# A change to a kernel

A Trainium2 kernel in raw Bass. Each change is traced through the code before it is run; then its result is given, and at the end why.

## The inputs

From the reference program:

~~~python
D_MODEL = 2048
BATCH = 1
SEQ = 512
DEPTH = 1
DEC_BATCH = 1
DEC_SEQ = 64
PAST_LEN = 128
CHUNK = 64
N_META = 16
HEAD_DIM = 64
MIX_WIDTH = D_MODEL
FOX_WIDTH = MIX_WIDTH // 2
SWA_WIDTH = MIX_WIDTH - FOX_WIDTH
N_FOX_HEADS = FOX_WIDTH // HEAD_DIM
N_SWA_HEADS = SWA_WIDTH // HEAD_DIM
N_SWA_KV = N_SWA_HEADS // 4
SWA_GROUP = N_SWA_HEADS // N_SWA_KV
SWA_KV_WIDTH = N_SWA_KV * HEAD_DIM
WINDOW = 128
WINDOW_CHUNKS = WINDOW // CHUNK
N_BUCKETS = 32
MAX_DISTANCE = 128
Q_BLOCK = 128
ALPHA = (2 * DEPTH) ** 0.25
BETA = (8 * DEPTH) ** -0.25
LN_EPS = 1e-5
NEG = -1e30
SCALE = HEAD_DIM ** -0.5
SPLIT_SIZES = (FOX_WIDTH, FOX_WIDTH, FOX_WIDTH, FOX_WIDTH, N_FOX_HEADS,
               SWA_WIDTH, SWA_KV_WIDTH, SWA_KV_WIDTH, SWA_WIDTH)
IN_COLS = sum(SPLIT_SIZES)
kernel_name = "hybrid_fox_swa_streaming_step"
_drawn_inputs = setup_inputs
def setup_inputs(seed: int = 0) -> dict:
    key = jax.random.key(seed)
    ks = jax.random.split(key, 16)
    swa_len = min(WINDOW, PAST_LEN)
    f32 = jnp.float32
    return {
        "x_prompt": jax.random.normal(ks[0], (BATCH, SEQ, D_MODEL), f32),
        "x_sample": jax.random.normal(ks[1], (DEC_BATCH, DEC_SEQ, D_MODEL), f32),
        "cache_fox_k": jax.random.normal(ks[2], (DEPTH, DEC_BATCH, PAST_LEN, N_FOX_HEADS, HEAD_DIM), f32),
        "cache_fox_v": jax.random.normal(ks[3], (DEPTH, DEC_BATCH, PAST_LEN, N_FOX_HEADS, HEAD_DIM), f32),
        "cache_fox_logf": jax.nn.log_sigmoid(2.0 + jax.random.normal(ks[4], (DEPTH, DEC_BATCH, PAST_LEN, N_FOX_HEADS), f32)),
        "cache_swa_k": jax.random.normal(ks[5], (DEPTH, DEC_BATCH, swa_len, N_SWA_KV, HEAD_DIM), f32),
        "cache_swa_v": jax.random.normal(ks[6], (DEPTH, DEC_BATCH, swa_len, N_SWA_KV, HEAD_DIM), f32),
        "meta_tokens": jax.random.normal(ks[7], (N_META, D_MODEL), f32),
        "w_in": jax.random.normal(ks[8], (DEPTH, D_MODEL, IN_COLS), f32) * D_MODEL ** -0.5,
        "b_forget": 2.0 + 0.5 * jax.random.normal(ks[9], (DEPTH, N_FOX_HEADS), f32),
        "swa_sinks": 0.5 * jax.random.normal(ks[10], (DEPTH, N_SWA_HEADS), f32),
        "rel_bias": 0.1 * jax.random.normal(ks[11], (N_BUCKETS, N_SWA_HEADS), f32),
        "w_out": jax.random.normal(ks[12], (DEPTH, MIX_WIDTH, D_MODEL), f32) * (MIX_WIDTH ** -0.5 * BETA),
        "ln_g": 1.0 + 0.05 * jax.random.normal(ks[13], (DEPTH, D_MODEL), f32),
        "ln_b": 0.02 * jax.random.normal(ks[14], (DEPTH, D_MODEL), f32),
    }
def setup_inputs(seed=0):
    import zlib
    import numpy as np
    out = dict(_drawn_inputs(seed))
    spreads = {}
    factors = {'cache_fox_k': 4.382,
     'cache_fox_v': 3.027,
     'cache_fox_logf': 8.0,
     'swa_sinks': 52.661,
     'rel_bias': 24.237,
     'ln_b': 2.793}
    for name, (base, spread) in spreads.items():
        noise = np.random.default_rng([zlib.crc32(name.encode()), seed]).standard_normal(out[name].shape)
        drawn = base * np.exp(spread * noise) if base else spread * noise
        out[name] = __import__('jax').numpy.asarray(drawn.astype(out[name].dtype))
    for name, factor in factors.items():
        out[name] = (out[name] * factor).astype(out[name].dtype)
    return out
~~~

## The kernel

This version passes the check below. Parts that the changes do not touch are left out, as marked.

~~~python
from contextlib import ExitStack
import numpy as np
import concourse.bass as bass
from concourse import mybir
F32 = mybir.dt.float32
F32R = mybir.dt.float32r
ALU = mybir.AluOpType
ACT = mybir.ActivationFunctionType
AX = mybir.AxisListType.X
P = 128
D_MODEL = 2048
SEQ, DEC_SEQ, PAST, N_META = 512, 64, 128, 16
HD, CHUNK = 64, 64
N_HEADS = 16
WINDOW = 128
N_BUCKETS, MAX_DISTANCE = 32, 128
SCALE = HD ** -0.5
ALPHA = 2.0 ** 0.25
LN_EPS = 1e-5
NEG = -1e30
KO = D_MODEL // P
TOK = N_META + SEQ + DEC_SEQ
NQ = SEQ + DEC_SEQ
NEW = N_META + SEQ
C_LEN = NEW + PAST + DEC_SEQ
C_SAMPLE = NEW
KEYS = NEW + DEC_SEQ + PAST
FOX_PAIRS = SWA_PAIRS = N_HEADS // 2
PAIRS = FOX_PAIRS + SWA_PAIRS
KV_SETS = FOX_PAIRS + 2
PROJ_TILES = 4 * FOX_PAIRS + 2 * 2 + 2 * SWA_PAIRS
NT = D_MODEL // 512
OUT_TILES = 4 * NT
W_TILES = PROJ_TILES + OUT_TILES
W_LEN = KO * P
X_CUTS = [0, 1, 2, 4, 6, 8, 10, 12, 14, 16]
X_PARTS = len(X_CUTS) - 1
MT = 5
NORM_CUTS = 4
REL = 384
SLOTS = 2
STEPS = 8
CACHED_AT = 3 * STEPS + 2
SUMS_AT = 2 * STEPS + 2
GATES_TURNED_AT = 3 * STEPS + 3
GROUPS = 4
OUT_STEPS = KO * MT // GROUPS
TILE_STEPS = OUT_STEPS // 4
QTILE = [3, 2, 1, 0, 4]
V_NEW, V_CACHE = 5, 6
def t5_bucket(rel):
    half, exact = N_BUCKETS // 2, N_BUCKETS // 4
    n = abs(rel)
    if n >= exact:
        j = 0
        while j < half - exact - 1 and n * n >= exact * exact * 2 ** (j + 1):
            j += 1
        n = exact + j
    return n + (half if rel > 0 else 0)
def bias_runs():
    buckets = [t5_bucket(i - 255) for i in range(REL)]
    cuts = [0] + [i for i in range(1, REL) if buckets[i] != buckets[i - 1]] + [REL]
    return [(a, b, buckets[a]) for a, b in zip(cuts, cuts[1:])]
class Values:
    META, NEW_KEYS, CACHED = 0, 5, 6
    @staticmethod
    def blocks():
        return ([(0, N_META)] + [(N_META + P * j, P) for j in range(3)], [(N_META + 3 * P, P), (NEW, DEC_SEQ)])
    @staticmethod
    def copies():
        return (P, 1, 3, 0, 1), (P, 4, 1, 1, 0), (DEC_SEQ, V_NEW, 1, 1, 1)
class Fox(Values):
    PIECES = 6
    @staticmethod
    def base(g):
        return 6 * g
    @staticmethod
    def first(i):
        return i + 1 if i else 0
    @staticmethod
    def keys(tile):
        return N_META + P * (tile + 1) if tile < 4 else PAST + DEC_SEQ
    @staticmethod
    def score_pieces(tile):
        return [(0, 272), (272, 528)] if tile == 3 else [(0, Fox.keys(tile))]
    @staticmethod
    def turned_blocks(tile):
        if tile == 4:
            return [(0, V_NEW), (DEC_SEQ, V_CACHE)]
        return [(N_META + P * j, j + 1) for j in range(tile + 1)]
    @staticmethod
    def meta(tile):
        return tile < 4
class Swa(Values):
    PIECES = 5
    @staticmethod
    def base(g):
        return 5 * g + FOX_PAIRS
    @staticmethod
    def first(i):
        return i
    @staticmethod
    def keys(tile):
        return {0: N_META + P, 4: PAST + DEC_SEQ}.get(tile, 2 * P)
    @staticmethod
    def score_pieces(tile):
        return [(0, Swa.keys(tile))]
    @staticmethod
    def turned_blocks(tile):
        if tile == 4:
            return [(0, V_NEW), (DEC_SEQ, V_CACHE)]
        if tile == 0:
            return [(N_META, 1)]
        return [(0, tile), (P, tile + 1)]
    @staticmethod
    def meta(tile):
        return tile == 0
    @staticmethod
    def bias_parts(tile):
        if tile == 4:
            return [(0, DEC_SEQ, PAST), (DEC_SEQ, PAST, 0)]
        return [(0, Swa.keys(tile), 2 * P - Swa.keys(tile))]
class Stretch:
    def __init__(self, tiles, n0, own=None, pair=None, kv=None, kind=None, g=None, kvs=None,
# ... lines 125 to 135 left out
        value = [x + 5 if final else min(x + 7, self.steps - 1) for x in score]
        self.score_at, self.turn_at, self.value_at = score, turn, value
        self.out_at = None if kind is None or keep else value[-1] + 2
        self.before_at = 0 if final else 2
# ... lines 140 to 144 left out
    def at(self, plan, s):
        return [i for i in range(5) if self.kind and plan[i] == s]
    def bank(self, k, h):
        return 2 + h if self.first and k == 1 else h
    def score_out(self, ps, head, piece, n):
        return ps[:, 5, 2 * P * head:2 * P * head + n] if self.final else ps[:, 2 + head + 2 * piece, 0:n]
    def scores_of_both(self, ps, a, b):
        if self.final:
            return ps[:, 5, :].rearrange("p (h n) -> p h n", h=2)[:, :, a:b]
        return ps[:, 2:4, a:b]
    def turn_out(self, ps, head, j):
        if self.final:
            return ps[:, 6, (2 * head + j) * P:(2 * head + j + 1) * P]
        return ps[:, 4 + head, j * P:(j + 1) * P]
    def turned_of_both(self, ps, n):
        both = ps[:, 6, :].rearrange("p (h n) -> p h n", h=2) if self.final else ps[:, 4:6, :]
        return both[:, :, 0:n * P].rearrange("p h (b q) -> p h b q", q=P)
    def turn_meta_out(self, ps, n):
        if self.final:
            return ps[0:2 * N_META, 6, n * P:(n + 1) * P]
        if n == 4:
            return ps[0:2 * N_META, 7, P:2 * P]
        return ps[0:2 * N_META, 4, n * P:(n + 1) * P]
    @staticmethod
    def value_bank_before(tile):
        return 6 if tile < 4 else 7
    def value_bank(self, tile):
        if self.final:
            return 7 if tile < 4 else 5
        return self.value_bank_before(tile)
def build(nc, xT, w_all, w_ff, b_f, lf_cache, k_cache, v_cache, sinks, rel, keep_k, keep_v,
          x_p, x_s, ln_g, ln_b, y_p, y_s, fkT, fvT, lf_out, skT, svT, kept_k, kept_v):
    ctx = ExitStack()
    with ctx:
        place = [(nc.sbuf_base + 63) // 64 * 64]
        def sb(name, shape, dt, at=None):
            size = int(np.prod(shape[1:])) * 4
            if at is None:
                at = place[0]
                place[0] += (size + 31) // 32 * 32
            return nc.alloc_sbuf_tensor_at(name, shape, dt, offset=at)
        def sem(name):
            return ctx.enter_context(nc.semaphore(name))
# ... lines 188 to 191 left out
        LOW = SEQ + 2 * DEC_SEQ
# ... lines 193 to 216 left out
        v_nat = sb("v_nat", [P, 7, P], F32)
        tb = sb("tb", [P, SLOTS, 2, N_META + SEQ], F32)
        tb_meta = sb("tb_meta", [P, SLOTS, 2 * N_META], F32)
        pts = [sb("pt0", [P, 2, 4, P], F32), sb("pt1", [P, 2, 3, P], F32)]
        cbc_at = place[0]
        cbc = sb("cbc", [P, 2, C_LEN], F32)
        bias = sb("bias", [P, 2, 2 * P], F32, at=cbc_at)
        ident = sb("ident", [P, P], F32)
        causal = sb("causal", [P, P], F32, at=spare_at + 2688)
        assert place[0] <= nc.sbuf_usable_end, place[0]
        neg_max, total, recip, sink_exp = (small[:, 6 * i:6 * i + 6].rearrange("p (a b) -> p a b", b=2)
                                           for i in range(4))
        sink_pair, neg_sink, own_meta = (small[:, 24 + 2 * i:26 + 2 * i] for i in range(3))
        wff_parts = sb("wff_parts", [P, KO, 3, N_HEADS], F32R, at=cbc_at + TOK * 4)
        wff = pts[1][:, 0, 0:2, :].rearrange("p a (b c) -> p (a b) c", c=N_HEADS)
        bias_rows, relT, lfc = pts[0][0:16, 0, 0:3, :], pts[0][0:16, 1, 0, 0:32], pts[0][0:16, 1, 1, :]
        bias_rows = bias_rows.rearrange("p a b -> p (a b)")
        gates_at = stage_at + PAIRS // 2 * TOK * 4
        gate_terms = sb("gate_terms", [N_HEADS, 5, TOK], F32, at=gates_at)
        z, e, u1, wk, az = (gate_terms[:, i, :] for i in range(5))
        cT = sb("cT", [N_HEADS, C_LEN], F32, at=gates_at + 5 * TOK * 4)
        ones = cbc[0:16, 0, 0:TOK]
        lfT = kT[0:16, :]
        more_at, norm_at = attention_at, attention_at + 4 * 4 * W_LEN
        wh += [sb(f"wh{2 + i}", [P, W_LEN], F32R, at=more_at + 2 * i * 4 * W_LEN) for i in range(2)]
        wl += [sb(f"wl{2 + i}", [P, W_LEN], F32R, at=more_at + (2 * i + 1) * 4 * W_LEN) for i in range(2)]
        stats = sb("stats", [P, MT, NT, 6], F32, at=norm_at)
        moments = sb("moments", [P, MT, 2], F32, at=norm_at + 512)
        rstd = sb("rstd", [P, 2, MT], F32, at=norm_at + 576)
        eps = sb("eps", [P, 1], F32, at=norm_at + 640)
        sample_high = sb("sample_high", [P, 512], F32, at=norm_at + 704)
        gain = sb("gain", [P, D_MODEL], F32, at=w_raw_at)
        shift = sb("shift", [P, D_MODEL], F32, at=w_raw_at + 4 * W_LEN)
        ps = ctx.enter_context(nc.psum_tensor("ps", [P, 8, 512], F32))
        T_BANK, O_BANK = 4, 6
        c_rows = nc.dram_tensor("c_rows", [N_HEADS, C_LEN], F32, kind="Internal").ap()
        rel_rows = nc.dram_tensor("rel_rows", [N_HEADS, REL], F32, kind="Internal").ap()
        rel_copies = nc.dram_tensor("rel_copies", [N_HEADS, P, REL], F32, kind="Internal").ap()
        x_loaded = [sem(f"x_loaded{i}") for i in range(X_PARTS)]
        wff_loaded, small_loaded = sem("wff_loaded"), sem("small_loaded")
        wff_high, wff_low = sem("wff_high"), sem("wff_low")
        w_part_loaded = [sem(f"w_part_loaded{i}") for i in range(6)]
        w_quarter_high, w_quarter_low = sem("w_quarter_high"), sem("w_quarter_low")
        w_loaded = [sem("w_loaded0"), sem("w_loaded1")]
        x_high, x_low = sem("x_high"), sem("x_low")
        w_high, w_low = sem("w_high"), sem("w_low")
        projected = [sem("projected0"), sem("projected1")]
        evacuated = [sem("evacuated0"), sem("evacuated1")]
        gates_joined = sem("gates_joined")
        gates_summed, gate_step, gate_exp = sem("gates_summed"), sem("gate_step"), sem("gate_exp")
        c_ready, c_stored, cq_turned, cq_ready = (sem(n) for n in ("c_ready", "c_stored", "cq_turned", "cq_ready"))
        lf_stored = sem("lf_stored")
        bias_made, bias_stored, bias_copied = sem("bias_made"), sem("bias_stored"), sem("bias_copied")
        constants, ones_made, own_made = sem("constants"), sem("ones_made"), sem("own_made")
        zeros, bias_masked = sem("zeros"), sem("bias_masked")
        row_terms_loaded = sem("row_terms_loaded")
        k_cached, v_cached = sem("k_cached"), sem("v_cached")
        q_high, k_high, k_doubled, k_split = (sem(n) for n in ("q_high", "k_high", "k_doubled", "k_split"))
        kc_high, kc_split = sem("kc_high"), sem("kc_split")
        k_stored, v_stored, kept_stored = sem("k_stored"), sem("v_stored"), sem("kept_stored")
        pair_terms = sem("pair_terms")
        silu_tanh = sem("silu_tanh")
        scored, score_read, masked, max_ready = sem("scored"), sem("score_read"), sem("masked"), sem("max_ready")
        max_raw, exp_done, sink_done, total_done, recip_done, scaled = (
            sem(n) for n in ("max_raw", "exp_done", "sink_done", "total_done", "recip_done", "scaled"))
        turned, turned_read = sem("turned"), sem("turned_read")
        valued, gated = sem("valued"), sem("gated")
        v_turned, v_ready = sem("v_turned"), sem("v_ready")
        mix_high, mix_low = sem("mix_high"), sem("mix_low")
        x_passed = sem("x_passed")
        rows_loaded, norm_loaded = [sem(f"rows_loaded{m}") for m in range(MT)], sem("norm_loaded")
        out_tile_done = sem("out_tile_done")
        out_summed, residual, stat_done = sem("out_summed"), sem("residual"), sem("stat_done")
        moments_ready, root_ready, rstd_ready, eps_ready, centred, normed = (
            sem(n) for n in ("moments_ready", "root_ready", "rstd_ready", "eps_ready", "centred", "normed"))
        sample_joined, sample_added = sem("sample_joined"), sem("sample_added")
        y_stored = sem("y_stored")
        pool_passed = sem("pool_passed")
        def whole(engine, run):
            run(Stretch("vgqk", 0, own=Fox, pair=0, kv=0, first=True))
            with engine.Fori(1, FOX_PAIRS) as g:
                run(Stretch("vgqk", 4 * g, own=Fox, pair=g, kv=g, kind=Fox, g=g - 1, kvs=g))
            for m in range(2):
                first, n0 = FOX_PAIRS + 4 * m, 4 * FOX_PAIRS + 10 * m
                run(Stretch("vgqk", n0, own=Swa, pair=first, kv=FOX_PAIRS + m, kind=Swa if m else Fox,
                            g=first - 1, kvs=FOX_PAIRS + m, turn_before=first - 2 if m else None, keep=True))
                with engine.Fori(first + 1, first + (4 if m == 0 else 3)) as g:
                    run(Stretch("gq", 2 * g + (n0 + 2 - 2 * first), own=Swa, pair=g, kind=Swa, g=g - 1,
                                kvs=FOX_PAIRS + m + 1, turn_before=g - 2, keep=True))
            run(Stretch("gq", PROJ_TILES - 2, own=Swa, pair=PAIRS - 1, kind=Swa, g=PAIRS - 2, kvs=KV_SETS,
                        turn_before=PAIRS - 3, keep=True, last=True))
            run(Stretch("", PROJ_TILES, kind=Swa, g=PAIRS - 1, kvs=KV_SETS, turn_before=PAIRS - 2, final=True))
        def span(kind_of_tile, h):
            if kind_of_tile in "kv":
                return h * (TOK // 2), TOK // 2
            return N_META + h * (NQ // 2), NQ // 2
        opening = [("x", 0), ("w", 0), ("w", 1), ("x", 1), ("x", 2), ("w", 2), ("w", 3), ("x", 3), ("x", 4), ("w", 4),
                   ("w", 5)] + [("x", i) for i in range(5, X_PARTS)]
        def x_part(i):
            return slice(X_CUTS[i], X_CUTS[i + 1])
        def w_part(i):
            first, n = ((0, 1), (1, 1), (2, 2))[i // 2]
            return i % 2, slice(first * (W_LEN // 4), (first + n) * (W_LEN // 4))
        def head_rows(head):
            return slice(HD * head, HD * head + HD)
        def out_split(weights, s):
            t, r = divmod(s, TILE_STEPS)
            if r in (1, 3):
                weights(PROJ_TILES + t + 1, (t + 1) % 2, r // 2, out_free(0, t + 1) if t else None)
        def out_free(nt, q, back=2):
            before, a = divmod(q - back, 4)
            return (out_summed, MT * (nt + before + 1)) if a == 3 else (out_tile_done, 3 * (nt + before) + a + 1)
        def mixed_at(s):
            last = PAIRS - 1
            return [k for k in range(1, PAIRS) if s == (k - 1 if k < last else 16)]
        last_order = [MT - 1, *range(MT - 1)]
        def last_bank(i):
            return (MT + i) % 8
        def norm_cut(i):
            return slice(i * (D_MODEL // NORM_CUTS), (i + 1) * (D_MODEL // NORM_CUTS))
        def row_range(m):
            return slice(0, P) if m < 4 else slice(P - DEC_SEQ, P)
# ... lines 339 to 352 left out
            def load_weights(n, slot, halves):
                sp.wait_ge(w_high, halves)
                sp.wait_ge(w_low, halves)
                sp.dma_start(w_raw[slot][:], w_all[bass.ds(n, 1)].rearrange("a p n -> p (a n)")
                             ).then_inc(w_loaded[slot], 16)
# ... lines 358 to 374 left out
        def _(pool):
            pool.dma_start(kept_k, keep_k).then_inc(kept_stored, 16)
            pool.dma_start(kept_v, keep_v).then_inc(kept_stored, 16)
            nc.gpsimd.memset(ident[:], 0.0).then_inc(constants, 1)
            nc.gpsimd.memset(causal[:], 0.0).then_inc(constants, 1)
            pool.wait_ge(constants, 2)
            nc.gpsimd.affine_select(out=ident[:], in_=ident[:], compare_op=ALU.not_equal, fill=1.0, base=0,
                                    pattern=[[-1, P]], channel_multiplier=1).then_inc(constants, 1)
            nc.gpsimd.affine_select(out=causal[:], in_=causal[:], compare_op=ALU.is_ge, fill=NEG, base=0,
                                    pattern=[[-1, P]], channel_multiplier=1).then_inc(constants, 1)
            nc.gpsimd.memset(q2[:, 2 * NQ:].bitcast(F32), 0.0).then_inc(zeros, 1)
            nc.gpsimd.memset(pt_meta[:], 0.0).then_inc(zeros, 1)
            nc.gpsimd.memset(v_nat[:, Values.META, :], 0.0).then_inc(zeros, 1)
            nc.gpsimd.memset(v_nat[:, V_NEW, :], 0.0).then_inc(zeros, 1)
            nc.gpsimd.memset(cq[:], 0.0).then_inc(zeros, 1)
            pool.wait_ge(constants, 4)
            pool.wait_ge(zeros, 5)
            nc.gpsimd.memset(k_low[HD:P, 0, :].bitcast(F32), 0.0).then_inc(zeros, 1)
            pool.wait_ge(zeros, 6)
            nc.gpsimd.memset(k_low[0:HD, 1, :].bitcast(F32), 0.0).then_inc(zeros, 1)
            pool.wait_ge(zeros, 7)
            nc.gpsimd.memset(own_meta, 1.0).then_inc(own_made, 1)
            pool.wait_ge(own_made, 1)
            nc.gpsimd.affine_select(out=own_meta, in_=own_meta, compare_op=ALU.is_ge, fill=0.0, base=0,
                                    pattern=[[-N_META, 2]], channel_multiplier=1).then_inc(own_made, 1)
            pool.wait_ge(own_made, 2)
            nc.gpsimd.affine_select(out=own_meta, in_=own_meta, compare_op=ALU.is_ge, fill=0.0, base=N_META - 1,
                                    pattern=[[N_META, 2]], channel_multiplier=-1).then_inc(own_made, 1)
            pool.wait_ge(own_made, 3)
            pool.wait_ge(bias_made, 1)
            pool.dma_start(rel_rows, bias_rows).then_inc(bias_stored, 16)
# ... lines 406 to 410 left out
            def load_bias(g):
                for i, (a, b, lo, hi) in enumerate(((0, CHUNK, 0, 3 * CHUNK), (CHUNK, P, CHUNK, 2 * P))):
                    base = rel_copies[bass.ds(2 * g - 2 * FOX_PAIRS, 2), a, P - 1 - a + lo:P - a + lo]
                    src = bass.AP(tensor=base.tensor, offset=base.offset,
                                  ap=[[REL - 1, b - a], [P * REL, 2], [1, hi - lo]])
                    pool.dma_start(bias[a:b, :, lo:hi], src).then_inc(row_terms_loaded, 16)
            def run(st):
# ... lines 418 to 430 left out
                if st.own is Fox:
# ... lines 432 to 435 left out
                    for head in range(2):
                        pool.dma_start(cbc[:, head, :], c_rows[bass.ds(2 * g + head, 1), :]
                                       .rearrange("a n -> (a n)").partition_broadcast(P)
                                       ).then_inc(row_terms_loaded, 16)
# ... lines 440 to 474 left out
        def _(act):
            def weights_high(n, slot, half, free=None):
                raw = slot % 2
                if half == 0:
                    act.wait_ge(w_loaded[raw], 8 * (n - raw))
                    if free is not None:
                        act.wait_ge(*free)
                a = half * (W_LEN // 2)
                nc.scalar.activation(wh[slot][:, a:a + W_LEN // 2], w_raw[raw][:, a:a + W_LEN // 2],
                                     ACT.Copy).then_inc(w_high, 1)
# ... lines 485 to 517 left out
            def cached_high(st):
                act.wait_ge(k_cached, 16 * st.kv + 16)
                for head in range(2):
                    for to in (head_rows(0), head_rows(1)):
                        ins = nc.scalar.activation(k2[to, head, TOK:], kc[head_rows(head), :], ACT.Copy)
                ins.then_inc(kc_high, 1)
            def probabilities(st, i):
                tile, n = QTILE[i], 5 * st.g + i + 1
                act.wait_ge(max_ready, n)
                for head in range(2):
                    t, nm = tb[:, i % SLOTS, head, 0:st.kind.keys(tile)], neg_max[:, i % 3, head:head + 1]
                    nc.scalar.activation(t, t, ACT.Exp, bias=nm, accum_out=total[:, i % 3, head:head + 1]
                                         ).then_inc(exp_done, 1)
                    if st.kind is Swa:
                        nc.scalar.activation(sink_exp[:, i % 3, head:head + 1], sink_pair[:, head:head + 1], ACT.Exp,
                                             bias=nm).then_inc(sink_done, 1)
            def keep_turned(st, i):
                tile, n = QTILE[i], len(st.kind.turned_blocks(QTILE[i]))
                if i >= 2:
                    act.wait_ge(valued, 5 * st.g + i - 1)
                act.wait_ge(turned, 5 * st.g + i + 1)
                ins = nc.scalar.activation(pts[i % 2][:, :, 0:n, :], st.turned_of_both(ps, n), ACT.Copy)
                if st.kind.meta(tile):
                    ins = nc.scalar.activation(pt_meta[0:2 * N_META, i % 2, :], st.turn_meta_out(ps, n), ACT.Copy)
                ins.then_inc(turned_read, 1)
            def opening_splits(st):
                act.wait_ge(wff_loaded, 16)
                nc.scalar.activation(wff_parts[:, :, 0, :], wff, ACT.Copy).then_inc(wff_high, 1)
                nc.scalar.activation(wff_parts[:, :, 1, :], wff, ACT.Copy).then_inc(wff_high, 1)
                for what, i in opening:
                    if what == "x":
                        act.wait_ge(x_loaded[i], 16)
                        nc.scalar.activation(xh[:, x_part(i), :], x_raw[:, x_part(i), :], ACT.Copy
                                             ).then_inc(x_high, 1)
                    else:
                        slot, a = w_part(i)
                        act.wait_ge(w_part_loaded[i], 16)
                        nc.scalar.activation(wh[slot][:, a], w_raw[slot][:, a], ACT.Copy
                                             ).then_inc(w_quarter_high if i < 2 else w_high, 1)
                gates()
                act.wait_ge(zeros, 7)
                weights_high(2, 0, 0, (projected[1], 1))
                evacuate(st, 0, 0)
                evacuate(st, 0, 1)
                weights_high(2, 0, 1)
                evacuate(st, 1, 0)
            def gates():
                act.wait_ge(gates_summed, 1)
                for h in range(2):
                    half = slice(h * (TOK // 2), (h + 1) * (TOK // 2))
                    ins = nc.scalar.activation(e[:, half], ps[32:48, O_BANK + h, 0:TOK // 2], ACT.Copy)
                ins.then_inc(gates_joined, 1)
                act.wait_ge(gate_step, 2)
                nc.scalar.activation(e, az, ACT.Exp, scale=-1.0).then_inc(gate_exp, 1)
                act.wait_ge(gate_step, 3)
                nc.scalar.activation(az, u1, ACT.Ln).then_inc(gate_exp, 1)
            def mixed_high(ko):
                act.wait_ge(gated, 2 * ko + 2)
                nc.scalar.activation(mix_parts[:, ko, 0:NQ], mixT[:, ko, 0:NQ], ACT.Copy).then_inc(mix_high, 1)
            def run(st):
                if st.first:
                    opening_splits(st)
                for s in range(st.begin, st.end + 1):
                    k, r = divmod(s, STEPS)
                    if r == 4 and k < len(st.tiles):
                        evacuate(st, k, 0)
                    if st.last and s == 15:
                        act.wait_ge(x_passed, 1)
                        mixed_high(0)
                    if r == 0 and 1 <= k <= len(st.tiles):
                        evacuate(st, k - 1, 1)
                    if k < len(st.tiles) and r in (1, 5):
                        n = st.n0 + k
                        weights_high(n + 1, (k + 1) % 2, r // 4,
                                     (projected[1], n))
                    for i in st.at(st.score_at, s - 1):
                        probabilities(st, i)
                    for i in st.at(st.turn_at, s - 1):
                        keep_turned(st, i)
                    if st.kv is not None and s == CACHED_AT:
                        cached_high(st)
                    if st.final:
                        out_split(weights_high, s)
                        for ko in mixed_at(s):
                            mixed_high(ko)
            whole(act, run)
            def join_sample(summed, bank):
                act.wait_ge(out_summed, summed)
                nc.scalar.activation(sample_high[P - DEC_SEQ:, :], ps[0:DEC_SEQ, bank, :], ACT.Copy
                                     ).then_inc(sample_joined, 1)
            act.wait_ge(k_stored, 16 * KV_SETS)
            act.wait_ge(v_stored, 16 * KV_SETS)
            with act.Fori(1, NT - 1) as nt:
                join_sample(MT * nt, MT - 1)
                for q in range(1, 5):
                    for half in range(2):
                        weights_high(PROJ_TILES + 4 * nt + q, q % 4, half, out_free(nt, q))
            for q in range(1, 4):
                for half in range(2):
                    weights_high(W_TILES - 4 + q, q, half, out_free(NT - 1, q, back=4))
            join_sample(MT * (NT - 1), MT - 1)
            act.wait_ge(eps_ready, 1)
            for i, m in enumerate(last_order):
                r = row_range(m)
                if i == 0:
                    act.wait_ge(residual, MT * (NT - 1))
                    join_sample(MT * (NT - 1) + 1, last_bank(i))
                act.wait_ge(moments_ready, i + 1)
                nc.scalar.activation(rstd[r, 0, m:m + 1], moments[r, m, 1:2], ACT.Sqrt,
                                     bias=eps[r, :]).then_inc(root_ready, 1)
        @block.vector
        def _(dve):
            def weights_low(n, slot, half, free=None):
                dve.wait_ge(w_high, 2 * n + half + 1)
                a = slice(half * (W_LEN // 2), (half + 1) * (W_LEN // 2))
                nc.vector.tensor_tensor(wl[slot][:, a], w_raw[slot % 2][:, a], wh[slot][:, a].bitcast(F32),
                                        ALU.subtract).then_inc(w_low, 1)
            def silu(st, k, h):
                dve.wait_ge(silu_tanh, 2 * st.pair + h + 1)
                nc.vector.scalar_tensor_tensor(out=at_pair(st.pair, h * (NQ // 2), NQ // 2), in0=g_tmp[:],
                                               scalar=1.0, in1=ps[:, st.bank(k, h), 0:NQ // 2], op0=ALU.add,
                                               op1=ALU.mult).then_inc(evacuated[h], 1)
            def low_parts(st, k, h):
                first, width = span(st.tiles[k], h)
                if st.tiles[k] == "q":
                    first -= N_META
                    for head in range(2):
# ... lines 645 to 655 left out
            def keys_low(keys, head, columns):
                r = head_rows(head)
                return nc.vector.tensor_tensor(k_low[r, head, columns], keys[r, :],
                                               k2[r, head, columns].bitcast(F32), ALU.subtract)
            def at_pair(g, first, width):
                return mixT[:, bass.ds(g, 1), first:first + width].rearrange("p a n -> p (a n)")
            def read_out(st, k, h):
                if st.tiles[k] == "g":
                    silu(st, k, h)
                elif st.tiles[k] in "qk":
                    low_parts(st, k, h)
            def pair_constants(st):
                if st.kind is Fox:
                    nc.vector.tensor_copy(cqp[:, 0:4, :], cq[:, 0:4, bass.ds(2 * st.g, 2)]).then_inc(pair_terms, 1)
                    nc.vector.tensor_copy(cqp[:, 4, :], cq[:, 4, bass.ds(2 * st.g, 2)]).then_inc(pair_terms, 1)
                else:
                    src = sink[:, bass.ds(2 * st.g - 2 * FOX_PAIRS, 2)]
                    nc.vector.tensor_copy(sink_pair, src).then_inc(pair_terms, 1)
                    nc.vector.tensor_scalar(neg_sink, src, -1.0, None, ALU.mult).then_inc(pair_terms, 1)
                dve.wait_ge(pair_terms, 2 * st.g + 2)
            def scores(st, i):
                tile, n = QTILE[i], 5 * st.g + i + 1
                rows_ = tb[:, i % SLOTS, :, :]
                keys = st.kind.keys(tile)
                base = st.kind.base(st.g) + st.kind.first(i)
# ... lines 681 to 685 left out
                for piece, (a, b) in enumerate(pieces):
                    dve.wait_ge(scored, base + piece + 1)
                    if st.kind is Fox:
                        c0 = a + (C_SAMPLE if tile == 4 else 0)
                        for head in range(2):
                            ins = nc.vector.scalar_tensor_tensor(
                                out=rows_[:, head, a:b], in0=st.score_out(ps, head, piece, b - a),
                                scalar=cqp[:, i, head:head + 1], in1=cbc[:, head, c0:c0 + b - a], op0=ALU.add,
                                op1=ALU.subtract)
                    else:
# ... lines 696 to 702 left out
                if st.kind is Fox:
# ... lines 704 to 707 left out
                    dve.wait_ge(masked, n)
                    nc.vector.tensor_reduce(nm, rows_[:, :, 0:keys], AX, ALU.max, negate=True).then_inc(max_ready, 1)
                else:
                    nc.vector.tensor_reduce(nm, rows_[:, :, 0:keys], AX, ALU.max, negate=True).then_inc(max_raw, 1)
                    dve.wait_ge(max_raw, n - 5 * FOX_PAIRS)
                    nc.vector.tensor_tensor(nm, nm, neg_sink, ALU.min).then_inc(max_ready, 1)
            def reciprocals(st, i):
                n = 5 * st.g + i + 1
                t, rc = total[:, i % 3, :], recip[:, i % 3, :]
                dve.wait_ge(exp_done, 2 * n)
                if st.kind is Swa:
                    dve.wait_ge(sink_done, 2 * n - 10 * FOX_PAIRS)
                    nc.vector.tensor_tensor(t, t, sink_exp[:, i % 3, :], ALU.add).then_inc(total_done, 1)
                    dve.wait_ge(total_done, n - 5 * FOX_PAIRS)
                nc.vector.reciprocal(rc, t).then_inc(recip_done, 1)
                dve.wait_ge(recip_done, n)
                first = 0
                if st.kind.meta(QTILE[i]):
                    first = N_META
                    nc.vector.tensor_tensor(tb_meta[:, i % SLOTS, :].rearrange("p (h n) -> p h n", h=2),
                                            tb[:, i % SLOTS, :, 0:N_META],
                                            rc.rearrange("p (h o) -> p h o", o=1).broadcast_to([P, 2, N_META]), ALU.mult)
                for head in range(2):
                    row = tb[:, i % SLOTS, head, first:st.kind.keys(QTILE[i])]
                    nc.vector.tensor_scalar(row, row, rc[:, head:head + 1], None, ALU.mult).then_inc(scaled, 1)
            def gate_heads(bank_of, g):
                for i, (tile, first, width) in enumerate(((0, 0, SEQ), (4, SEQ, DEC_SEQ))):
                    dve.wait_ge(valued, 5 * g + 4 + i)
                    m = at_pair(g, first, width)
                    nc.vector.scalar_tensor_tensor(out=m, in0=ps[:, bank_of(tile), 0:width], scalar=0.5, in1=m,
                                                   op0=ALU.mult, op1=ALU.mult).then_inc(gated, 1)
            def keep_values(st):
                dve.wait_ge(v_turned, 2 * st.kv + 1)
                mask = own_meta[0:2 * N_META, :].rearrange("p (h o) -> p h o", o=1).broadcast_to([2 * N_META, 2, HD])
                nc.vector.tensor_tensor(v_nat[0:2 * N_META, Values.META, :].rearrange("p (h c) -> p h c", h=2),
                                        ps[0:2 * N_META, T_BANK, 0:P].rearrange("p (h c) -> p h c", h=2), mask, ALU.mult
                                        ).then_inc(v_ready, 1)
                for rows_, b0, n, bank, j in Values.copies():
                    dve.wait_ge(v_turned, 2 * st.kv + bank + 1)
                    nc.vector.tensor_copy(v_nat[0:rows_, b0:b0 + n, :],
                                          ps[0:rows_, T_BANK + bank, j * P:(j + n) * P]
                                          .rearrange("p (b q) -> p b q", q=P)).then_inc(v_ready, 1)
            def bias_table():
                for a, b, bucket in bias_runs():
                    ins = nc.vector.tensor_copy(bias_rows[:, a:b],
                                                relT[:, bucket:bucket + 1].broadcast_to([16, b - a]))
                ins.then_inc(bias_made, 1)
            def opening_splits(st):
                nc.vector.memset(ones, 1.0).then_inc(ones_made, 1)
                dve.wait_ge(wff_high, 2)
                nc.vector.tensor_tensor(wff_parts[:, :, 2, :], wff, wff_parts[:, :, 0, :].bitcast(F32),
                                        ALU.subtract).then_inc(wff_low, 1)
                for what, i in opening:
                    if what == "x":
                        dve.wait_ge(x_high, i + 1)
                        nc.vector.tensor_tensor(xl[:, x_part(i), :], x_raw[:, x_part(i), :],
                                                xh[:, x_part(i), :].bitcast(F32), ALU.subtract).then_inc(x_low, 1)
                    else:
                        slot, a = w_part(i)
                        if i < 2:
                            dve.wait_ge(w_quarter_high, i + 1)
                        else:
                            dve.wait_ge(w_high, i - 1)
                        nc.vector.tensor_tensor(wl[slot][:, a], w_raw[slot][:, a], wh[slot][:, a].bitcast(F32),
                                                ALU.subtract).then_inc(w_quarter_low if i < 2 else w_low, 1)
                dve.wait_ge(small_loaded, 4 * 16)
                bias_table()
                dve.wait_ge(zeros, 7)
                dve.wait_ge(own_made, 3)
                gate_logs()
                weights_low(2, 0, 0)
                weights_low(2, 0, 1)
                silu(st, 1, 0)
            def gate_logs():
                dve.wait_ge(gates_joined, 1)
                for h in range(2):
                    half = slice(h * (TOK // 2), (h + 1) * (TOK // 2))
                    ins = nc.vector.scalar_tensor_tensor(
                        out=z[:, half], in0=ps[0:16, O_BANK + h, 0:TOK // 2], scalar=bf[:], in1=e[:, half],
                        op0=ALU.add, op1=ALU.add)
                ins.then_inc(gate_step, 1)
                dve.wait_ge(gate_step, 1)
                nc.vector.scalar_tensor_tensor(out=az, in0=z, scalar=-1.0, in1=z, op0=ALU.mult,
                                               op1=ALU.max).then_inc(gate_step, 1)
                dve.wait_ge(gate_exp, 1)
                nc.vector.tensor_scalar(u1, e, 1.0, None, ALU.add).then_inc(gate_step, 1)
                dve.wait_ge(gate_step, 3)
                nc.vector.tensor_scalar(wk, u1, -1.0, 1e-30, ALU.add, ALU.max).then_inc(gate_step, 1)
                dve.wait_ge(gate_step, 4)
                nc.vector.reciprocal(wk, wk).then_inc(gate_step, 1)
            def gate_sums():
                dve.wait_ge(gate_step, 5)
                dve.wait_ge(gate_exp, 2)
                nc.vector.scalar_tensor_tensor(out=wk, in0=az, scalar=1e-30, in1=wk, op0=ALU.max,
                                               op1=ALU.mult).then_inc(gate_step, 1)
                dve.wait_ge(gate_step, 6)
                nc.vector.scalar_tensor_tensor(out=wk, in0=wk, scalar=1.0, in1=e, op0=ALU.min,
# ... lines 805 to 808 left out
                dve.wait_ge(gate_step, 8)
                dve.wait_ge(ones_made, 1)
                for i, (out, src, start) in enumerate((
                        (cT[:, 0:NEW], lfT[:, 0:NEW], 0.0), (cT[:, TOK:], lfc, 0.0),
# ... lines 813 to 818 left out
            def keep_gates():
                dve.wait_ge(cq_turned, 1)
                nc.vector.tensor_copy(cq[:, 0:4, :], ps[:, O_BANK, 0:64].rearrange("p (a b) -> p a b", b=16)
                                      ).then_inc(cq_ready, 1)
                nc.vector.tensor_copy(cq[0:DEC_SEQ, 4, :], ps[0:DEC_SEQ, O_BANK, 64:80]).then_inc(cq_ready, 1)
                dve.wait_ge(cq_ready, 2)
            def mixed_low(ko):
                dve.wait_ge(mix_high, ko + 1)
                for to, first, last in ((LOW, 0, SEQ), (NQ, SEQ, NQ)):
                    ins = nc.vector.tensor_tensor(mix_parts[:, ko, to:to + last - first], mixT[:, ko, first:last],
                                                  mix_parts[:, ko, first:last].bitcast(F32), ALU.subtract)
                ins.then_inc(mix_low, 1)
# ... lines 831 to 870 left out
            def at_column_tile(m, nt):
                return rows[row_range(m), m, bass.ds(nt * 512, 512)]
# ... lines 873 to 885 left out
            def row_stats(nt, i, m):
                dve.wait_ge(residual, MT * nt + i + 1)
                out = stats[row_range(m), m, bass.ds(nt, 1), :].rearrange("p a b -> p (a b)")
                nc.vector.bn_stats(out, at_column_tile(m, nt)).then_inc(stat_done, 1)
            def split_low(t, slot):
                for half in range(2):
                    weights_low(PROJ_TILES + t, slot, half)
# ... lines 893 to 907 left out
            for i, m in enumerate(last_order):
                r = row_range(m)
                add_residual(NT - 1, i, m, last_bank(i))
                row_stats(NT - 1, i, m)
                dve.wait_ge(stat_done, MT * (NT - 1) + i + 1)
                nc.vector.bn_aggr(moments[r, m, :], stats[r, m, :, :].rearrange("p a b -> p (a b)")
                                  ).then_inc(moments_ready, 1)
                dve.wait_ge(norm_loaded, 32)
                dve.wait_ge(moments_ready, i + 1)
                for j in range(NORM_CUTS):
                    c = norm_cut(j)
                    nc.vector.scalar_tensor_tensor(out=rows[r, m, c], in0=rows[r, m, c], scalar=moments[r, m, 0:1],
                                                   in1=gain[r, c], op0=ALU.subtract,
                                                   op1=ALU.mult).then_inc(centred, 1)
                    if j == 0:
                        dve.wait_ge(root_ready, i + 1)
                        nc.vector.reciprocal(rstd[r, 1, m:m + 1], rstd[r, 0, m:m + 1]).then_inc(rstd_ready, 1)
                dve.wait_ge(rstd_ready, i + 1)
                for j in range(NORM_CUTS):
                    c = norm_cut(j)
                    dve.wait_ge(centred, NORM_CUTS * i + j + 1)
                    nc.vector.scalar_tensor_tensor(out=rows[r, m, c], in0=rows[r, m, c], scalar=rstd[r, 1, m:m + 1],
                                                   in1=shift[r, c], op0=ALU.mult, op1=ALU.add).then_inc(normed, 1)
        @block.tensor
        def _(pe):
            def project(st, k, h, quarter):
                n = st.n0 + k
                if quarter == 0:
                    pe.wait_ge(evacuated[h], 1 if st.first and k == 2 else n)
                if h == 0 and quarter % 2 == 0:
                    pe.wait_ge(w_low, 2 * n + quarter // 2 + 1)
                products(st, k, h, range(4 * quarter, 4 * quarter + 4))
            def products(st, k, h, chunks):
                first, width = span(st.tiles[k], h)
                for ko in chunks:
                    w = slice(ko * P, (ko + 1) * P)
                    for i, (a, b) in enumerate(((wh, xh), (wh, xl), (wl, xh))):
                        ins = nc.tensor.matmul(ps[:, st.bank(k, h), 0:width], a[k % 2][:, w],
                                               b[:, ko, first:first + width],
                                               start=(ko == 0 and i == 0), stop=(ko == KO - 1 and i == 2))
                    if ko == KO - 1:
                        ins.then_inc(projected[h], 1)
                    elif st.last and k == 1 and h == 1 and ko == 3:
                        ins.then_inc(x_passed, 1)
            def opening_products(st):
                def ahead(i):
                    if i > X_PARTS - 3:
                        return ()
                    return range(x_part(i).start, KO if i == X_PARTS - 3 else x_part(i).stop)
                pe.wait_ge(wff_low, 1)
                for i in range(X_PARTS):
                    pe.wait_ge(x_low, i + 1 if i < X_PARTS - 3 else X_PARTS)
                    if i == X_PARTS - 1:
                        pe.wait_ge(constants, 4)
                        pe.wait_ge(zeros, 7)
                    chunks = range(x_part(i).start, x_part(i).stop)
                    for ko in ahead(i):
                        w = wff_parts[:, ko, :, :].rearrange("p a b -> p (a b)")
                        for h in range(2):
                            half = slice(h * (TOK // 2), (h + 1) * (TOK // 2))
                            for x in (xh, xl):
                                ins = nc.tensor.matmul(ps[0:48, O_BANK + h, 0:TOK // 2], w, x[:, ko, half],
                                                       start=(ko == 0 and x is xh), stop=(ko == KO - 1 and x is xl))
                    if i == X_PARTS - 3:
                        ins.then_inc(gates_summed, 1)
                    for k in range(2):
                        if chunks.start == 0:
                            pe.wait_ge(w_quarter_low, k + 1)
                        elif chunks.start % 4 == 0 and chunks.start <= KO // 2:
                            pe.wait_ge(w_low, 2 * (chunks.start // 8) + k + 1)
                        if k == 0 or i < X_PARTS - 2:
                            for h in range(2):
                                products(st, k, h, chunks)
                for h in range(2):
                    products(st, 1, h, range(x_part(X_PARTS - 2).start, KO))
            def turn_gates():
                pe.wait_ge(c_ready, 3)
                for index in range(5):
                    tile = QTILE[index]
                    first, q = (N_META + P * tile, P) if tile < 4 else (NEW, DEC_SEQ)
                    ins = nc.tensor.transpose(ps[0:q, O_BANK, 16 * index:16 * index + 16], cT[:, first:first + q],
                                              ident[0:16, 0:16])
                ins.then_inc(cq_turned, 1)
            def score(st, i):
                tile = QTILE[i]
                if i == 0:
                    for h in range(2):
                        pe.wait_ge(evacuated[h], st.n0)
                if tile == 4:
                    pe.wait_ge(kc_split, st.kvs)
                    pieces = [(NEW, KEYS)]
                elif st.kind is Swa and tile:
                    pieces = [(N_META + P * (tile - 1), N_META + P * (tile + 1))]
                else:
                    pieces = st.kind.score_pieces(tile)
                for piece, (a, b) in enumerate(pieces):
                    p = st.kind.first(i) + piece
                    if piece:
# ... lines 1006 to 1008 left out
                    for head in range(2):
# ... lines 1010 to 1013 left out
                        out = st.score_out(ps, head, piece, b - a)
                        nc.tensor.matmul(out, queries, k2[:, head, a:b], start=True, stop=False)
                        ins = nc.tensor.matmul(out, queries, k_low[:, head, a:b], start=False, stop=True)
                    ins.then_inc(scored, 1)
            def turn(st, i):
# ... lines 1019 to 1026 left out
                for head in range(2):
                    pe.wait_ge(scaled, 2 * n + head + 1)
                    for j, (first, _) in enumerate(blocks):
                        ins = nc.tensor.transpose(st.turn_out(ps, head, j), tb[:, i % SLOTS, head, first:first + P],
                                                  ident[:])
                if st.kind.meta(tile):
                    ins = nc.tensor.transpose(st.turn_meta_out(ps, len(blocks)), tb_meta[:, i % SLOTS, :], ident[:])
                ins.then_inc(turned, 1)
            def values(st, i):
# ... lines 1036 to 1048 left out
                for j, (moving, block_) in enumerate(blocks):
                    for head in range(2):
                        ins = nc.tensor.matmul(ps[head_rows(head), st.value_bank(tile), first:first + q],
                                               v_nat[:, block_, HD * head:HD * head + HD], moving[:, head, 0:q],
                                               start=(j == 0), stop=(j == len(blocks) - 1))
                ins.then_inc(valued, 1)
            def turn_values(st):
                for h in range(2):
                    pe.wait_ge(evacuated[h], st.n0 + 1)
                if st.kind:
                    pe.wait_ge(turned_read, 5 * st.g + 5)
                    pe.wait_ge(gated, 2 * st.g + (0 if st.keep else 2))
                for bank, blocks in enumerate(Values.blocks()):
                    for j, (first, w) in enumerate(blocks):
                        src = v_twice[:] if w == N_META else vT[:, first:first + w]
                        ins = nc.tensor.transpose(ps[0:src.shape[1], T_BANK + bank, j * P:(j + 1) * P], src, ident[:])
                    ins.then_inc(v_turned, 1)
            def out_group(tile, slot, ko, m, bank):
# ... lines 1067 to 1074 left out
                for i, (a, b) in enumerate(products):
                    ins = nc.tensor.matmul(ps[:, bank, :], a, b[slot][:, w], start=(ko == 0 and i == 0),
                                           stop=(ko == KO - 1 and i == len(products) - 1))
                return ins
            def out_chunk_waits(t, ko):
                if ko % 2 == 0:
                    pe.wait_ge(w_low, 2 * PROJ_TILES + 2 * t + ko % 4 // 2 + 1)
                pe.wait_ge(mix_low, ko + 1)
# ... lines 1083 to 1099 left out
            def run(st):
                if st.first:
                    opening_products(st)
                for s in range(st.begin, st.end):
                    k, r = divmod(s, STEPS)
                    for i in st.at(st.value_at, s):
                        values(st, i)
                    for i in st.at(st.turn_at, s):
                        turn(st, i)
                    for i in st.at(st.score_at, s):
# ... lines 1110 to 1139 left out
def head_columns():
    fox = list(range(N_HEADS))
    group = N_HEADS // 4
    swa = [8 * m + group * e + p for m in range(2) for p in range(4) for e in range(2)]
    return fox, swa
def kernel(x_prompt, x_sample, cache_fox_k, cache_fox_v, cache_fox_logf, cache_swa_k, cache_swa_v,
# ... lines 1146 to 1153 left out
    def columns(first, heads):
        return np.concatenate([np.arange(first + HD * h, first + HD * h + HD) for h in heads])
# ... lines 1156 to 1175 left out
    def cached_keys(c):
        return c.transpose(1, 2, 0).reshape(-1, P, PAST)
    def cached_values(c):
        return c.reshape(PAST, -1, P).transpose(1, 0, 2)
# ... lines 1180 to 1203 left out
    for name, a in arrays.items():
        ins[f"in_{name}"] = np.ascontiguousarray(a)
        args[name] = nc.dram_tensor(f"in_{name}", a.shape, F32, kind="ExternalInput").ap()
    for name, shape in outputs.items():
        args[name] = nc.dram_tensor(f"out_{name}", shape, F32, kind="ExternalOutput").ap()
# ... lines 1209 to 1211 left out
    def split(a, heads):
        a = a.T.reshape(1, 1, TOK, heads, HD)
        return a[:, :, :NEW], a[:, :, NEW:]
# ... lines 1215 to 1226 left out
~~~

## The check

Each version is built for the chip and then run in the instruction-level simulator with its race detector on. The run must end, and the outputs must be finite and agree with the reference within bounds. A version can fail by a data race, a semaphore race, a deadlock, NaN or inf, wrong values, a read of memory that it has not written, or a refusal by the build. The simulator fills memory that was never written with NaN and refuses most reads of bytes that still belong to an earlier tile.

## Change 1, to the kernel above

~~~diff
--- before.py
+++ after.py
@@ -19,6 +19,7 @@
 LN_EPS = 1e-5
 NEG = -1e30
 KO = D_MODEL // P
+WARM = 6
 TOK = N_META + SEQ + DEC_SEQ
 NQ = SEQ + DEC_SEQ
 NEW = N_META + SEQ
@@ -267,7 +268,7 @@
         c_ready, c_stored, cq_turned, cq_ready = (sem(n) for n in ("c_ready", "c_stored", "cq_turned", "cq_ready"))
         lf_stored = sem("lf_stored")
         bias_made, bias_stored, bias_copied = sem("bias_made"), sem("bias_stored"), sem("bias_copied")
-        constants, ones_made, own_made = sem("constants"), sem("ones_made"), sem("own_made")
+        warm_ready, constants, ones_made, own_made = sem("warm_ready"), sem("constants"), sem("ones_made"), sem("own_made")
         zeros, bias_masked = sem("zeros"), sem("bias_masked")
         row_terms_loaded = sem("row_terms_loaded")
         k_cached, v_cached = sem("k_cached"), sem("v_cached")
@@ -590,10 +591,10 @@
                         n = st.n0 + k
                         weights_high(n + 1, (k + 1) % 2, r // 4,
                                      (projected[1], n))
+                    for i in st.at(st.turn_at, s - 1):
+                        keep_turned(st, i)
                     for i in st.at(st.score_at, s - 1):
                         probabilities(st, i)
-                    for i in st.at(st.turn_at, s - 1):
-                        keep_turned(st, i)
                     if st.kv is not None and s == CACHED_AT:
                         cached_high(st)
                     if st.final:
@@ -753,6 +754,7 @@
                                                 relT[:, bucket:bucket + 1].broadcast_to([16, b - a]))
                 ins.then_inc(bias_made, 1)
             def opening_splits(st):
+                nc.vector.memset(tb[:, 0, 0, 0:3 * P], 0.0).then_inc(warm_ready, 1)
                 nc.vector.memset(ones, 1.0).then_inc(ones_made, 1)
                 dve.wait_ge(wff_high, 2)
                 nc.vector.tensor_tensor(wff_parts[:, :, 2, :], wff, wff_parts[:, :, 0, :].bitcast(F32),
@@ -954,6 +956,9 @@
                     if i > X_PARTS - 3:
                         return ()
                     return range(x_part(i).start, KO if i == X_PARTS - 3 else x_part(i).stop)
+                pe.wait_ge(warm_ready, 1)
+                for _ in range(WARM):
+                    nc.tensor.matmul(ps[:, T_BANK, 0:2 * P], tb[:, 0, 0, 0:P], tb[:, 0, 0, P:3 * P], start=True, stop=True)
                 pe.wait_ge(wff_low, 1)
                 for i in range(X_PARTS):
                     pe.wait_ge(x_low, i + 1 if i < X_PARTS - 3 else X_PARTS)
~~~

### Trace

1. Hunks in order.
 - `WARM = 6`: a constant.
 - `warm_ready`: one more semaphore.
 - ACT `run`: `keep_turned` (reads PSUM 4/5 and, for a meta block with n == 4, 7; in the final stretch 6; writes `pts`, `pt_meta`) now precedes `probabilities` (writes `tb`, `total`, `sink_exp`).
 - DVE `opening_splits`: memset of `tb[:, 0, 0, 0:384]`, incrementing `warm_ready`.
 - PE `opening_products`: a wait on `warm_ready`, then six matmuls from `tb` into bank 4, columns 0..255.

2. Names and counts. `whole` runs the first stretch once, outside `Fori`, so `warm_ready` gets one increment and `pe.wait_ge(warm_ready, 1)` has one meeting. The printed semaphores number under the 256 on the core, of which some are reserved. `for _ in range(WARM)` binds a name local to `opening_products`.

3. Operand legality. The stationary operand is `tb[:, 0, 0, 0:P]`, 128 by 128 F32; the moving one is 128 by 256 F32. The output is 256 fp32, 1024 bytes, inside one 2 KiB bank. Plain F32 matmuls already exist in `values` with `v_nat` and `pts`. The third index of `tb` is head and the last has 528 columns, so 384 fits. Both operands are zero after the memset, giving finite products.

4. Does another opening write land in those `tb` bytes? `tb` is allocated without `at`, between `v_nat` and `tb_meta`. Printed overlays sit elsewhere: `wff` in `pts[1]`, `bias_rows`, `relT` and `lfc` in `pts[0]`, gate terms on the stage, `ones` and `wff_parts` on `cbc`. The lines placing `x_raw` are left out. The gate terms end at 18944+11840+2880 = 33664 bytes within the stage. The `wh2`/`wl2` overlay from `attention_at` is filled only by output weights, long after the warm reads.

5. Can the first real write of `tb` overtake the warm reads? `scores` on DVE does `dve.wait_ge(scored, base + piece + 1)`. `scored` comes from a PE matmul issued after all six warm ones, and the skill states that MATMULs start and complete in program order. The write therefore follows the reads. It also follows the memset, because PE passed `warm_ready` before reaching that score.

6. Bank 4. Opening projections use banks 0..3 (`bank` gives 0,1 for k=0 and 2,3 for k=1); gate products use 6 and 7. ACT and DVE reads in the opening touch 6, 7 and projection banks. Later bank 4 is written by PE transposes, and `keep_values` reads after `v_turned`. The skill's warning about `first_mm` clearing bits of another open group finds no open group in bank 4. Each warm matmul is complete in itself with start and stop, so repeats overwrite. No collision pair appears.

7. The ACT swap: can `keep_turned(i')` block where `probabilities(i)` did not? Both are for PE step s-1. PE's visible order there is values, turn, score. `turn(i')` precedes `score(i)`, so `turned` for i' never depends on exp of i. Could i equal i'? Then PE would turn before scoring the same tile and wait for `scaled` for ever, so turn is strictly later than score and exp(i') is already issued at an earlier ACT step.

8. The other wait: `act.wait_ge(valued, 5 * st.g + i - 1)`. For i'=0 and 1 it is absent. For i'=2, g=0 it wants 1, meaning tile index 0; for i'=4 it wants 3, meaning index 2. Values run at score+7 (clipped to steps-1), or score+5 in the final stretch. Could values(i'-2) sit behind turn(i), which now needs a later exp? Nonfinal turns share banks 4/5 and `pts` has two buffers, so another turn cannot safely reuse the bank before `keep_turned(i')` reads it. That needs values(i'-2) ahead. The exact `turn_at` list, `turn`'s waits and the DVE `run` order are left out, so this part stays partly open.

9. Data under the swap. `keep_turned(i')` writes `pts[i' % 2]`, whose last reader is values(i'-2), waited. `probabilities` touches `tb`, `total` and `sink_exp`, disjoint from it. At i'=0 the old `pts[0]` contents are ordered through `turned` <- `scaled` <- `scores(0)`, not through exp of a later tile. `reciprocals` counts `exp_done` to 2n and `sink_done` to 2n-80; neither sequence changes its internal order. `evacuate` and `weights_high` still come first in the step, so their place relative to both calls is kept.

10. Weighing. The riskiest new access is the warm read of `tb[:, 0, 0, 0:384]`; `pe.wait_ge(warm_ready, 1)` orders its write, and `scored` orders its overwrite. The leftover risk is a deadlock from the swapped ACT order through the unprinted schedule, which the PE order argues against. The forecast is a pass.

Verdict before the run: it passes the check (chance of passing: 90 in 100).

### Result

The version passed the check.

## Why change 1 passed

A near version read memory that it had not written, or went out of bounds:

~~~text
RuntimeError: Attempt to read data for sbuf tensor cbc_80 (id: 37) accessed memory that's potentially conflicting with
  - wff_parts_84 (line 186, 
~~~

From that version to this one:

~~~diff
--- before.py
+++ after.py
@@ -755,5 +755,5 @@
                 ins.then_inc(bias_made, 1)
             def opening_splits(st):
-                nc.vector.memset(cbc[:, 1, 0:4 * P], 0.0).then_inc(warm_ready, 1)
+                nc.vector.memset(tb[:, 0, 0, 0:3 * P], 0.0).then_inc(warm_ready, 1)
                 nc.vector.memset(ones, 1.0).then_inc(ones_made, 1)
                 dve.wait_ge(wff_high, 2)
@@ -959,5 +959,5 @@
                 pe.wait_ge(warm_ready, 1)
                 for _ in range(WARM):
-                    nc.tensor.matmul(ps[:, T_BANK, 0:2 * P], cbc[:, 1, 0:P], cbc[:, 1, P:3 * P], start=True, stop=True)
+                    nc.tensor.matmul(ps[:, T_BANK, 0:2 * P], tb[:, 0, 0, 0:P], tb[:, 0, 0, P:3 * P], start=True, stop=True)
                 pe.wait_ge(wff_low, 1)
                 for i in range(X_PARTS):
~~~

The easiest place to break was the choice of scratch for the warm matmuls. In the near version they read `cbc[:, 1, 0:3 * P]`. `cbc` holds two rows of 720 words, so that read covers bytes 2880 to 4416 from `cbc_at`. The memset there covered 2880 to 4928. `wff_parts` is placed `at=cbc_at + TOK * 4`, that is from 2368, for 3072 bytes, to 5440. Both ranges lie inside it. ACT fills `wff_parts` after only `act.wait_ge(wff_loaded, 16)`, with nothing ordering it against the memset or the PE reads. The message names exactly this pair, `cbc` and `wff_parts`.

This version uses `tb[:, 0, 0, 0:3 * P]`, 1536 bytes per partition allocated without `at`, on which no printed overlay is live during the opening. `pe.wait_ge(warm_ready, 1)` orders the memset before the matmuls. `dve.wait_ge(scored, base + piece + 1)` orders the first scores write after them, since matmuls complete in program order (the Trainium skill, TensorE page). The results go to bank 4, while the opening products use 0 to 3, 6 and 7. `turn_values` overwrites bank 4 later on PE, before `keep_values` reads it.

The ACT swap holds because PE issues turns before scores in a step, and `keep_turned` waits on `turned` and `valued`. The exact step lists are not printed.

On a chip. No chip run of this version is shown, and a pass in the simulator leaves that open.

The trace in hindsight. The forecast was right. Steps 4 and 5 decided it: no live overlay on `tb` in the opening, and `scored` before the overwrite. Step 4 placed `wff_parts` on `cbc`, the very overlap that broke the near version. It left the placing of `x_raw` open, since those lines are left out; the pass shows no conflict there in the simulator. Step 8 was a guess from what another turn "cannot safely reuse", not from printed waits, and rested on the missing `turn_at` list and `turn`; the pass settles that the swapped ACT order does not deadlock in that run.

To carry over. When warm-up matmuls borrow an existing buffer, compute the byte range of the slice and compare it with every tensor placed by `at=` that is live then, and find the wait that orders the buffer's first real write after the borrowed reads.
